# A change to a kernel

A Trainium2 kernel in raw Bass. Each change is traced through the code before it is run; then its result is given, and at the end why.

## The inputs

From the reference program:

~~~python
D_MODEL = 1024
BATCH = 1
SEQ = 512
DEPTH = 1
D_MIX = D_MODEL
D_A = D_MIX // 2
D_B = D_MIX - D_A
HEAD_A = 64
G_A = D_A // HEAD_A
HEAD_B = 64
H_B = D_B // HEAD_B
CHUNK = 128
DECAY_RANK = 64
ICLR_RANK = 64
LN_EPS = 1e-5
GN_EPS = 64e-5
ALPHA = (2 * DEPTH) ** 0.25
BETA = (8 * DEPTH) ** -0.25
N_COLS_A = 3 * D_A
N_COLS_B = 4 * D_B + DECAY_RANK + ICLR_RANK
N_COLS = N_COLS_A + N_COLS_B
DEPTH_2 = 2
CTX_LEN = 256
GRID_W = 64
N_MIXERS = 3
E_BRANCH = 2 * D_MODEL
MLA_HEADS = D_MODEL // 64
MLA_NOPE = 128
MLA_ROPE = 64
MLA_V = 128
MLA_WIDTH = MLA_HEADS * MLA_V
MLA_Q_RANK = D_MODEL // 4
MLA_KV_RANK = D_MODEL // 8
MLA_SPLITS = (MLA_Q_RANK, MLA_Q_RANK + MLA_KV_RANK, MLA_Q_RANK + MLA_KV_RANK + MLA_ROPE)
MLA_IN = MLA_Q_RANK + MLA_KV_RANK + MLA_ROPE + MLA_WIDTH
ROPE_BASE = 10000.0
Q_BLOCK = 128
S5_GROUP = 16
S5_GROUPS = E_BRANCH // S5_GROUP
S5_STATE = 64
S5_CHUNK = 128
DT_MIN = 0.001
DT_MAX = 0.1
CONV_WIDTH = 31
CONV_PAD = CONV_WIDTH // 2
def setup_inputs(seed=0):
    out = dict(first_inputs(seed))
    for name, value in second_inputs(seed + 1).items():
        if name != "x":
            out[name + "_2"] = value
    return out
def setup_inputs(seed=0):
    import zlib
    import numpy as np
    out = dict(_drawn_inputs(seed))
    spreads = {}
    factors = {'b_ada': 3.985,
     'ln_v_g': 8.0,
     'ln_v_b': 8.0,
     'b_spatial': 3.405,
     'w_up': 3.04,
     'k_k': 5.125,
     'k_a': 3.3,
     'gn_g': 7.695,
     'gn_b': 8.0,
     'ln_b': 2.761,
     'c_2': 2.767,
     'ctx_2': 8.0,
     'c_ctx_2': 8.0,
     'b_mod_2': 8.0,
     'mla_w_in_2': 2.946,
     'mla_q_norm_2': 8.0,
     'mla_kv_norm_2': 8.0,
     'mla_w_uq_2': 8.0,
     'mla_w_uk_2': 8.0,
     'mla_w_uv_2': 3.115,
     'mla_w_out_2': 3.155,
     's5_w_in_2': 4.412,
     's5_lam_re_2': 64.0,
     's5_lam_im_2': 64.0,
     's5_log_dt_2': 64.0,
     's5_b_re_2': 64.0,
     's5_b_im_2': 64.0,
     's5_c_re_2': 64.0,
     's5_c_im_2': 64.0,
     's5_d_2': 4.871,
     's5_w_glu_2': 4.421,
     's5_b_glu_2': 51.104,
     's5_w_out_2': 4.358}
    for name, (base, spread) in spreads.items():
        noise = np.random.default_rng([zlib.crc32(name.encode()), seed]).standard_normal(out[name].shape)
        drawn = base * np.exp(spread * noise) if base else spread * noise
        out[name] = __import__('jax').numpy.asarray(drawn.astype(out[name].dtype))
    for name, factor in factors.items():
        out[name] = (out[name] * factor).astype(out[name].dtype)
    return out
~~~

## The kernel

This version passes the check below. Parts that the changes do not touch are left out, as marked.

~~~python
import math
from contextlib import ExitStack
import numpy as np
import concourse.bass as bass
from concourse import mybir
ALU = mybir.AluOpType
ACT = mybir.ActivationFunctionType
AX = mybir.AxisListType
F32 = mybir.dt.float32
F32R = mybir.dt.float32r
P = 128
BANK = 512
# ... lines 13 to 18 left out
TT = T // P
D_A = D_B = D // 2
HEAD = 64
NPAIR = D_B // P
CHUNK = 64
NCHUNK = T // CHUNK
# ... lines 25 to 27 left out
LEVELS = 5
# ... lines 29 to 36 left out
GROUPS, STATE, GS = 128, 64, 16
PAIRS = GROUPS // 2
STEP = 8
C_LAT, C_CTX = T // STEP, CTX // STEP
C_ALL = C_CTX + C_LAT
TILE_PAIRS = PAIRS // KE
TPD = 2 * TILE_PAIRS
# ... lines 44 to 56 left out
CHUNK_MASKS = ["diag2_lower", "diag2_upper", "incl_upper", "strict_upper",
# ... lines 58 to 70 left out
def constants():
    r = np.arange(P)
    row, col = r[:, None], r[None, :]
    same = lambda n: row // n == col // n
# ... lines 75 to 80 left out
    t, u = row % CHUNK, np.arange(CHUNK)[None, :]
    near = lambda n: t // n == u // n
    masks["diag2_lower"] = near(2) & (u < t)
    masks["diag2_upper"] = near(2) & (t < u)
    masks["incl_upper"] = t <= u
    masks["strict_upper"] = t < u
    for level in range(1, LEVELS + 1):
        n = 2 ** level
        masks[f"level{level}"] = near(2 * n) & (t // n < u // n)
    out = {k: np.asarray(masks[k], np.float32) for k in MASKS + CHUNK_MASKS}
    out["reset"] = np.tile((np.arange(T) % CHUNK != 0).astype(np.float32), (P, 1))
# ... lines 92 to 102 left out
N_MASKS = len(MASKS) * P + len(CHUNK_MASKS) * CHUNK
# ... lines 104 to 137 left out
    def up(self, *step):
        self.value += 1
        if step:
            self.mark(*step)
        return self.value
def build(nc, io, known):
# ... lines 144 to 147 left out
    with memory:
        psum = memory.enter_context(nc.psum_tensor("psum", [P, 8, BANK], F32))
        pe_done = memory.enter_context(nc.semaphore("pe_done"))
        act_done = memory.enter_context(nc.semaphore("act_done"))
        dve_done = memory.enter_context(nc.semaphore("dve_done"))
# ... lines 153 to 155 left out
        pe_count, act_count = Count("pe", steps), Count("act", steps)
        dve_count, pool_count = Count("dve", steps), Count("pool", steps)
        def at(*step):
            who, count = known.get(step, ("pe", 1))
            return done[who], count
# ... lines 161 to 195 left out
        def sb(stack, name, shape):
            return stack.enter_context(nc.sbuf_tensor(name, [P] + shape, F32))
# ... lines 198 to 216 left out
        def mask(name):
            if name in CHUNK_MASKS:
                n = len(MASKS) * P + CHUNK_MASKS.index(name) * CHUNK
                return const[:, n:n + CHUNK]
            n = MASKS.index(name)
            return const[:, n * P:(n + 1) * P]
# ... lines 223 to 244 left out
        def bank(n, a=0, b=BANK):
            return psum[:, n, a:b]
        def flat(a, b):
            return psum[:, :, :].rearrange("p b n -> p (b n)")[:, a:b]
        def over(ap, n):
            return ap.unsqueeze(1).broadcast_to([P, n, ap.shape[-1]])
# ... lines 251 to 277 left out
        def add_rows_dve(dve, n, src):
# ... lines 279 to 282 left out
            src = src.rearrange("p (i v) -> p i v", v=2)
            if part in (2, 3):
                nc.vector.scalar_tensor_tensor(out=dst, in0=src, scalar=1.0, in1=bias, op0=ALU.add, op1=ALU.add).then_inc(dve_done, 1)
            else:
                nc.vector.tensor_tensor(dst, src, bias, ALU.add).then_inc(dve_done, 1)
            dve.wait_ge(dve_done, dve_count.up("vec", n, "added"))
        class LayerNorm:
# ... lines 290 to 296 left out
            def sums(self, b):
                return flat(b * BANK + T - self.tokens, b * BANK + T)
            def ones_product(self, b, src, start, stop):
                parts = [(flat(b * BANK, b * BANK + T), self.tokens - T, T)]
                if self.tokens > T:
                    parts = [(flat(b * BANK - CTX, b * BANK), 0, CTX)] + parts
                for o, a, n in parts:
                    ins = nc.tensor.matmul(o, mask("ones"), src[:, a:a + n], start=start, stop=stop)
# ... lines 305 to 320 left out
            def var_pe(self, pe):
                for k in (0, 1, 2, 3, 6, 4, 7):
# ... lines 323 to 326 left out
                    for q in range(4):
                        ins = nc.tensor.matmul(bank(self.var_bank, 0, self.quarter)[32 * q:32 * q + 32, :], mask("ones")[:, 0:32],
# ... lines 329 to 331 left out
            def spread_pe(self, pe):
                pe.wait_ge(*at(self.name, "rate"))
                edge = self.tokens - T
                for q in range(4):
                    a, b = q * self.quarter, (q + 1) * self.quarter
                    pick = mask("ident")[:, 32 * q:32 * q + 1].broadcast_to([P, P])
# ... lines 338 to 371 left out
            def out_act(self, act, k, dst, src):
                act.wait_ge(*at(self.name, "scaled", k))
                nc.scalar.activation(dst, src, ACT.Identity, bias=self.shift(k), scale=self.gain(k)).then_inc(act_done, 1)
                act.wait_ge(act_done, act_count.up(self.name, "out", k))
        def phase_end(engine, count, phase, mark=True):
# ... lines 377 to 557 left out
        up = sb(first, "up", [D_B])
# ... lines 559 to 639 left out
        def gmlp_norm(dve):
            v3 = vT[:, :, :].rearrange("p t (g d) -> p (t g) d", d=HEAD)
            s3 = vsq[:, :, :].rearrange("p t (g d) -> p (t g) d", d=HEAD)
            dve.wait_ge(*at("v_gelu"))
            nc.vector.tensor_reduce(vstat[:, 0, :], v3, AX.X, ALU.add).then_inc(dve_done, 1)
            dve.wait_ge(dve_done, dve_count.up())
            nc.vector.tensor_scalar(vstat[:, 1, :], vstat[:, 0, :], 1.0 / HEAD, None, ALU.mult).then_inc(dve_done, 1)
            dve.wait_ge(dve_done, dve_count.up())
            nc.vector.tensor_tensor(v3, v3, along(vstat[:, 1, :], HEAD), ALU.subtract).then_inc(dve_done, 1)
# ... lines 649 to 651 left out
            nc.vector.tensor_reduce(vstat[:, 2, :], s3, AX.X, ALU.add).then_inc(dve_done, 1)
# ... lines 653 to 656 left out
            nc.vector.tensor_tensor(v3, v3, along(vstat[:, 0, :], HEAD), ALU.mult).then_inc(dve_done, 1)
            dve.wait_ge(dve_done, dve_count.up())
            dve.wait_ge(gmlp_loaded, 16 * 4)
            nc.vector.tensor_tensor(vT[:, :, :], vT[:, :, :], over(lnv[:, 0, :], TT), ALU.mult).then_inc(dve_done, 1)
            dve.wait_ge(dve_done, dve_count.up())
            nc.vector.tensor_tensor(vT[:, :, :], vT[:, :, :], over(lnv[:, 1, :], TT), ALU.add).then_inc(dve_done, 1)
            dve.wait_ge(dve_done, dve_count.up("v_norm"))
        def v_std_act(act):
            act.wait_ge(*at("v_squares"))
            nc.scalar.activation(vstat[:, 3, :], vstat[:, 2, :], ACT.Sqrt, bias=eps[:, 0:1],
                                 scale=1.0 / HEAD).then_inc(act_done, 1)
# ... lines 668 to 722 left out
        def mixing_pe(pe, q):
# ... lines 724 to 728 left out
            for e in range(2):
                g = 2 * q + e
                for tt in range(TT):
                    ins = nc.tensor.matmul(psum[64 * e:64 * e + 64, 6 + q % 2, tt * P:(tt + 1) * P],
                                           vT[:, tt, g * HEAD:(g + 1) * HEAD], w_sp[:, g, :],
# ... lines 734 to 736 left out
        def mixing_dve(dve, q):
# ... lines 738 to 740 left out
            nc.vector.tensor_tensor(m3, bank(6 + q % 2).rearrange("p (t c) -> p t c", t=TT),
                                    over(b_sp[:, q, :], TT), ALU.add).then_inc(dve_done, 1)
# ... lines 743 to 749 left out
        rw = ExitStack()
        kscale = sb(rw, "kscale", [2, NPAIR])
        key_rate = sb(rw, "key_rate", [2, 2 * TT])
        a_cm = sb(rw, "a_cm", [T])
# ... lines 754 to 760 left out
        b_cm = sb(rw, "b_cm", [T])
        be_cm = sb(rw, "be_cm", [T])
        decay_eye = sb(rw, "decay_eye", [2, NCHUNK, HEAD])
        tms = [sb(rw, "tm_0", [TT, 4, P])]
        unit = {}
        for e in range(2):
            for name in ("AT", "AKT"):
                unit[name, e] = sb(rw, f"{name}_{e}", [TT, CHUNK])
            for name in ("ZZ", "UA", "AL"):
                unit[name, e] = sb(rw, f"{name}_{e}", [2, TT, CHUNK])
        tms.append(sb(rw, "tm_1", [TT, 4, P]))
        for e in range(2):
            unit["RBT", e] = sb(rw, f"RBT_{e}", [2, TT, CHUNK])
            unit["RKT", e] = sb(rw, f"RKT_{e}", [2, TT, CHUNK])
            unit["W", e] = sb(rw, f"W_{e}", [TT, P])
        r_read = sb(rw, "r_read", [T])
        carry = sb(rw, "carry", [NCHUNK, HEAD])
        inject = sb(rw, "inject", [NCHUNK, HEAD])
        states = sb(rw, "states", [NCHUNK, HEAD])
        gn_sq = sb(rw, "gn_sq", [T])
        gn_rate = sb(rw, "gn_rate", [2, 2 * TT])
        DECAY = -math.exp(-0.5)
        def half(e):
            return slice(64 * e, 64 * e + 64)
        def tt4(ap):
            return ap.rearrange("p (t c) -> p t c", t=TT)
        def by_parity(ap):
            return ap.rearrange("p (t o c) -> p o t c", o=2, c=CHUNK)
        def chunks_by_parity(ap):
            return ap.rearrange("p (t o) c -> p o t c", o=2)
        def two_banks(b, a):
            return psum[:, b:b + 2, a:a + TT * CHUNK].rearrange("p o (t c) -> p o t c", t=TT)
        def X(e, a=0, n=TT * CHUNK):
            return bank(e, a, a + n)
        def Y(e, a=0, n=TT * CHUNK):
            return bank(2 + e, a, a + n)
        def loop_batches(i):
            return [FIRST_GATE + 3 * i + j for j in range(3)]
        def rwkv_start_dve(dve):
            nc.vector.tensor_scalar(kscale[:, 0, :], col("k_a"), -1.0, 1.0, ALU.mult, ALU.add).then_inc(dve_done, 1)
            dve.wait_ge(dve_done, dve_count.up("kscale"))
        def rwkv_start_act(act):
            nc.scalar.activation(wdad[0:64, :], wdad[0:64, :], ACT.Tanh).then_inc(act_done, 1)
            act.wait_ge(act_done, act_count.up("tanh_wd"))
        def gate_silu_act(act):
            for q in range(NPAIR):
                nc.scalar.activation(rkvg[:, 12 + q, :], rkvg[:, 12 + q, :], ACT.Silu).then_inc(act_done, 1)
                act.wait_ge(act_done, act_count.up("gn", "gate", q))
        def prep_raw_pe(pe, q):
            if q == 0:
                pe.wait_ge(*at("tanh_wd"))
                pe.wait_ge(up_loaded, 16)
                pe.wait_ge(*at("mixed", 3))
            else:
                pe.wait_ge(*at("rw", q - 1, "bonus"))
                pe.wait_ge(*at("rw", q - 1, "tm", TT - 1))
            cs = slice(q * P, (q + 1) * P)
            nc.tensor.matmul(bank(6), up[0:64, cs], wdad[0:64, :], start=True, stop=True).then_inc(pe_done, 1)
            pe_count.up("rw", q, "w_raw")
            nc.tensor.matmul(bank(7), up[64:128, cs], wdad[64:128, :], start=True, stop=True).then_inc(pe_done, 1)
            pe_count.up("rw", q, "a_raw")
        def head_sums_pe(out, src):
            for tt in range(TT):
                ins = nc.tensor.matmul(out[:, 2 * tt:2 * tt + 2], src[:, tt * P:(tt + 1) * P], mask("block_ones")[:, 0:P:HEAD],
                                       start=True, stop=True)
            return ins
        def spread_pe(out, rate):
            for tt in range(TT):
                for e in range(2):
                    ins = nc.tensor.matmul(out[half(e), tt * P:(tt + 1) * P],
                                           rate[:, 2 * tt + e:2 * tt + e + 1].broadcast_to([P, HEAD]), mask("ident"),
# ... lines 832 to 844 left out
        def prep_rk_sum_pe(pe, q):
            pe.wait_ge(*at("rw", q, "rk"))
            pe.wait_ge(*at("rw", q, "rate"))
            nc.tensor.matmul(bank(7), mask("block_ones"), tmp[:, :], start=True, stop=True).then_inc(pe_done, 1)
            pe_count.up("rw", q, "rk_sum")
        def prep_turn_pe(pe, q, tt):
# ... lines 851 to 858 left out
            for n, src in enumerate((a_cm[:, ts], be_cm[:, ts], ke_cm[:, ts], rkvg[:, 8 + q, ts])):
                ins = nc.tensor.transpose(bank(6 + tt % 2, n * P, (n + 1) * P), src, mask("ident"))
# ... lines 861 to 881 left out
        def prep_exp_act(act, q, part):
            act.wait_ge(*at("rw", q, "G"))
            if part == 0:
                nc.scalar.activation(a_cm[:, :], a_cm[:, :], ACT.Exp, scale=DECAY).then_inc(act_done, 1)
# ... lines 886 to 893 left out
        def prep_tm_act(act, q, tt):
# ... lines 895 to 897 left out
            nc.scalar.activation(tms[q % 2][:, tt, :, :], bank(6 + tt % 2).rearrange("p (n c) -> p n c", n=4),
# ... lines 899 to 906 left out
        def prep_decays_dve(dve, q):
            nc.vector.tensor_tensor(a_cm[:, :], g_cm[:, :], be_cm[:, :], ALU.subtract).then_inc(dve_done, 1)
            dve_count.up()
            g3 = g_cm[:, :].rearrange("p (c t) -> p c t", t=CHUNK)
            nc.vector.tensor_tensor(ke_cm[:, :].rearrange("p (c t) -> p c t", t=CHUNK),
                                    g3[:, :, CHUNK - 1:CHUNK].broadcast_to([P, NCHUNK, CHUNK]), g3,
# ... lines 913 to 933 left out
        def prep_operands_dve(dve, q, part):
            v = nc.vector
            r_ = rkvg[:, q, :]
            if part == 0:
                dve.wait_ge(*at("rw", q, "exp_nG"))
                v.scalar_tensor_tensor(out=a_cm[:, :], in0=kk[:, :], scalar=-1.0, in1=a_cm[:, :],
                                       op0=ALU.mult, op1=ALU.mult).then_inc(dve_done, 1)
                dve_count.up()
                v.tensor_tensor(b_cm[:, :], b_rate[:, :], k_cm[:, :], ALU.mult).then_inc(dve_done, 1)
# ... lines 943 to 952 left out
                dve.wait_ge(dve_done, dve_count.up("rw", q, "operands"))
        def prep_bonus_dve(dve, q):
            dve.wait_ge(*at("rw", q, "rk_sum"))
            nc.vector.tensor_tensor(rkvg[:, 4 + q, :], bank(7), rkvg[:, 8 + q, :], ALU.mult).then_inc(dve_done, 1)
            dve.wait_ge(dve_done, dve_count.up("rw", q, "bonus"))
        def prep_decay_eye_dve(dve, q):
            ends = g_cm[:, :].rearrange("p (c t) -> p c t", t=CHUNK)[:, :, CHUNK - 1:CHUNK]
            nc.vector.tensor_tensor(decay_eye[:, q % 2, :, :], over(mask("dup")[:, 0:HEAD], NCHUNK),
                                    ends.broadcast_to([P, NCHUNK, HEAD]), ALU.mult).then_inc(dve_done, 1)
            dve.wait_ge(dve_done, dve_count.up("rw", q, "decay_eye"))
        def products_pe(pe, q):
            pe.wait_ge(*at("rw", q, "operands"))
            pe.wait_ge(*at("rw", q, "tm", TT - 1))
            if q > 0:
                pe.wait_ge(*at("rw", q - 1, "r_read_copied"))
# ... lines 968 to 997 stand in the diff
                ZZ, AL, AKT = unit["ZZ", e], unit["AL", e], unit["AKT", e]
                if level == 1:
                    pe.wait_ge(*at("rw", q, "AT_copied", e))
                    pe.wait_ge(*at("rw", q, "RKT_masked", e))
                    pe.wait_ge(*at("rw", q, "Z0", e))
                else:
                    pe.wait_ge(*at("rw", q, ("Z", level - 1), e))
                if level == 2:
                    pe.wait_ge(*at("rw", q, ("U_copied", 1), e))
# ... lines 1007 to 1013 stand in the diff
                ZZ, UA = unit["ZZ", e], unit["UA", e]
                if level == 1:
# ... lines 1016 to 1024 stand in the diff
                ZZ, UA = unit["ZZ", e], unit["UA", e]
                pe.wait_ge(*at("rw", q, ("Z", LEVELS), e))
                pe.wait_ge(*at("rw", q, ("U_copied", LEVELS), e))
                for tt in range(TT):
                    for part in range(2):
                        for odd in range(2):
                            h = half(odd)
                            src = tms[q % 2][h, tt, 0, half(e)] if part == 0 else UA[h, 1, tt, :]
                            ins = nc.tensor.matmul(psum[h, 2 + e, tt * P + part * HEAD:tt * P + (part + 1) * HEAD], ZZ[h, 1, tt, :], src,
                                                   start=True, stop=True)
                ins.then_inc(pe_done, 1)
                pe_count.up("rw", q, "W", e)
        def chunk_maps_pe(pe, q):
            tm = tms[q % 2]
            for e in range(2):
                pe.wait_ge(*at("rw", q, "W_copied", e))
            for tt in range(TT):
                for odd in range(2):
                    h = half(odd)
                    for e in range(2):
                        ins = nc.tensor.matmul(psum[half(e), odd, tt * CHUNK:(tt + 1) * CHUNK], unit["W", e][h, tt, 0:HEAD],
                                               unit["RBT", e][h, q % 2, tt, :], start=True, stop=True)
            ins.then_inc(pe_done, 1)
            pe_count.up("rw", q, "r_read")
            for tt in range(TT):
                for odd in range(2):
                    h = half(odd)
                    for e in range(2):
                        nc.tensor.matmul(psum[half(e), 2 + odd, tt * HEAD:(tt + 1) * HEAD], unit["W", e][h, tt, 0:HEAD],
                                         tm[h, tt, 1, half(e)], start=True, stop=True)
                for part in range(2):
                    for odd in range(2):
                        h = half(odd)
                        for e in range(2):
                            lhs, rhs = ((tm[h, tt, 1, half(e)], unit["W", e][h, tt, HEAD:P]),
                                        (tm[h, tt, 2, half(e)], tm[h, tt, 3, half(e)]))[part]
                            ins = nc.tensor.matmul(psum[half(e), 2 + odd, 256 + tt * HEAD:256 + (tt + 1) * HEAD], lhs, rhs,
                                                   start=(part == 0), stop=(part == 1))
            ins.then_inc(pe_done, 1)
            pe_count.up("rw", q, "chunks")
        def at_act(act, q):
            for e in range(2):
                act.wait_ge(*at("rw", q, "products"))
                nc.scalar.activation(unit["AT", e][:, :, :], tt4(Y(e)), ACT.Copy).then_inc(act_done, 1)
                act_count.up("rw", q, "AT_copied", e)
        def u_act_(act, q, level):
            for e in range(2):
                act.wait_ge(*at("rw", q, ("U", level), e))
                if level == 2:
                    nc.scalar.activation(unit["UA", e][:, :, :, :], bank(2 + e).rearrange("p (a t c) -> p a t c", a=2, t=TT),
                                         ACT.Copy).then_inc(act_done, 1)
                else:
                    nc.scalar.activation(unit["UA", e][:, 0, :, :], tt4(Y(e)), ACT.Copy).then_inc(act_done, 1)
                act.wait_ge(act_done, act_count.up("rw", q, ("U_copied", level), e))
        def w_act_(act, q):
            for e in range(2):
                act.wait_ge(*at("rw", q, "W", e))
                nc.scalar.activation(unit["W", e][:, :, :], tt4(Y(e, 0, BANK)), ACT.Copy).then_inc(act_done, 1)
                act_count.up("rw", q, "W_copied", e)
        def inject_act(act, q):
            act.wait_ge(*at("rw", q, "carry"))
            nc.scalar.activation(chunks_by_parity(inject[:, :, :]), two_banks(2, 256), ACT.Copy).then_inc(act_done, 1)
            act_count.up("rw", q, "inject")
        def rwkv_unit_pool(pool, q):
            for level in range(1, LEVELS + 1):
                for e in range(2):
                    pool.wait_ge(*at("rw", q, "AT_copied", e))
                    if level > 2:
                        pool.wait_ge(*at("rw", q, ("U", level - 2), e))
                    nc.gpsimd.tensor_tensor(unit["AL", e][:, level % 2, :, :], unit["AT", e][:, :, :],
                                            over(mask(f"level{level}"), TT), ALU.mult).then_inc(pool_done, 1)
                    pool.wait_ge(pool_done, pool_count.up("rw", q, ("AL", level), e))
        def z0_dve(dve, q):
            v = nc.vector
            dve.wait_ge(*at("rw", q, "products"))
            for e in range(2):
                Z = unit["ZZ", e][:, 0, :, :]
                v.tensor_tensor(Z, tt4(X(e)), over(mask("diag2_lower"), TT), ALU.mult).then_inc(dve_done, 1)
                dve.wait_ge(dve_done, dve_count.up())
                v.tensor_tensor(Z, Z, over(mask("dup")[:, 0:CHUNK], TT), ALU.add).then_inc(dve_done, 1)
                dve_count.up("rw", q, "Z0", e)
                v.tensor_tensor(unit["RBT", e][:, q % 2, :, :], tt4(X(e, 256)), over(mask("incl_upper"), TT), ALU.mult).then_inc(dve_done, 1)
# ... lines 1107 to 1120 stand in the diff
                dve.wait_ge(*at("rw", q, "AKT"))
                v.tensor_tensor(unit["AKT", e][:, :, :], tt4(X(e)), over(mask("strict_upper"), TT), ALU.mult).then_inc(dve_done, 1)
                dve.wait_ge(dve_done, dve_count.up("rw", q, "AKT_masked", e))
        def dz_dve(dve, q, level):
            for e in range(2):
                dve.wait_ge(*at("rw", q, ("dZ", level), e))
                if level < LEVELS:
                    ZZ = unit["ZZ", e][:, :, :, :]
                    nc.vector.tensor_tensor(ZZ, bank(e).rearrange("p (a t c) -> p a t c", a=2, t=TT), ZZ, ALU.add).then_inc(dve_done, 1)
                else:
                    ZT = unit["ZZ", e][:, 1, :, :]
                    nc.vector.tensor_tensor(ZT, tt4(X(e, 256)), ZT, ALU.add).then_inc(dve_done, 1)
                dve.wait_ge(dve_done, dve_count.up("rw", q, ("Z", level), e))
        def chunk_maps_dve(dve, q):
            v = nc.vector
            dve.wait_ge(*at("rw", q, "r_read"))
            v.tensor_tensor(by_parity(r_read[:, :]), two_banks(0, 0), by_parity(rkvg[:, q, :]), ALU.add).then_inc(dve_done, 1)
            dve_count.up("rw", q, "r_read_copied")
            if q > 0:
                gn_rate_dve(dve, q - 1)
            dve.wait_ge(*at("rw", q, "chunks"))
            v.tensor_tensor(chunks_by_parity(carry[:, :, :]), two_banks(2, 0), chunks_by_parity(decay_eye[:, q % 2, :, :]),
                            ALU.add).then_inc(dve_done, 1)
            dve.wait_ge(dve_done, dve_count.up("rw", q, "carry"))
        def state_at(rows, c):
            return inject[rows, 0, :] if c == 1 else states[rows, c, :]
        def state_pe(pe, q, c):
            if c == 1:
                pe.wait_ge(*at("rw", q, "inject"))
                if q > 0:
                    pe.wait_ge(*at("gn", q - 1, "scaled"))
            else:
                pe.wait_ge(*at("rw", q, "state", c))
            for e in range(2):
                ins = nc.tensor.matmul(psum[half(e), 4, c * HEAD:(c + 1) * HEAD], carry[half(e), c, :], state_at(half(e), c),
# ... lines 1156 to 1158 left out
        def state_dve_(dve, q, c):
            dve.wait_ge(*at("rw", q, "state_mm", c))
            nc.vector.tensor_tensor(states[:, c + 1, :], bank(4, c * HEAD, (c + 1) * HEAD), inject[:, c, :],
                                    ALU.add).then_inc(dve_done, 1)
            dve.wait_ge(dve_done, dve_count.up("rw", q, "state", c + 1))
        def y_pe_(pe, q, last_batch):
            pe.wait_ge(*at("rw", q, "state", NCHUNK - 1))
            pe.wait_ge(*at("vec", last_batch, "added"))
            tm = tms[q % 2]
            for tt in range(TT):
                for part in range(2):
                    for odd in range(2):
                        h = half(odd)
                        for e in range(2):
                            lhs, rhs = ((unit["W", e][h, tt, HEAD:P], unit["RBT", e][h, q % 2, tt, :]),
                                        (tm[h, tt, 3, half(e)], unit["RKT", e][h, q % 2, tt, :]))[part]
                            ins = nc.tensor.matmul(psum[half(e), 4 + odd, tt * CHUNK:(tt + 1) * CHUNK], lhs, rhs,
# ... lines 1176 to 1178 left out
            for c in range(1, NCHUNK):
                tt, odd = divmod(c, 2)
                for e in range(2):
                    ins = nc.tensor.matmul(psum[half(e), 4 + odd, tt * CHUNK:(tt + 1) * CHUNK], state_at(half(e), c),
                                           r_read[half(e), c * CHUNK:(c + 1) * CHUNK],
# ... lines 1184 to 1190 left out
        def gn_sum_pe(pe, q):
            pe.wait_ge(*at("rw", q, "y_copied"))
            nc.tensor.matmul(bank(4), mask("block_ones"), rkvg[:, q, :], start=True, stop=True).then_inc(pe_done, 1)
# ... lines 1194 to 1202 left out
        def gn_centre_dve(dve, q):
            y = rkvg[:, q, :]
            dve.wait_ge(*at("gn", q, "sum"))
            nc.vector.scalar_tensor_tensor(out=y, in0=bank(4), scalar=-1.0 / HEAD, in1=y, op0=ALU.mult, op1=ALU.add).then_inc(dve_done, 1)
# ... lines 1207 to 1211 left out
        def gn_std_act(act, q):
            act.wait_ge(*at("gn", q, "ss"))
            nc.scalar.activation(gn_rate[:, 0, :], bank(5, 0, 2 * TT), ACT.Sqrt, bias=eps[:, 1:2], scale=1.0 / HEAD).then_inc(act_done, 1)
# ... lines 1215 to 1251 left out
        def vec_add_dve(dve, n):
            src = vec_bank(n, P, P + 8)
            if n >= FIRST_MOD:
                add_rows_dve(dve, n, src)
# ... lines 1256 to 1258 left out
            nc.vector.tensor_tensor(ada[:, a:a + FOUR], src[:, 0:8:2], col("b_ada")[:, a:a + FOUR], ALU.add).then_inc(dve_done, 1)
# ... lines 1260 to 1262 left out
            for tt in range(TT):
                prep_turn_pe(pe, 0, tt)
        def rwkv_first_act(act):
            for tt in range(TT):
                prep_tm_act(act, 0, tt)
        def rwkv_first_dve(dve):
            prep_bonus_dve(dve, 0)
            prep_decay_eye_dve(dve, 0)
        def rwkv_pe(pe, i):
            prep, scan, batches = i + 1 < NPAIR, i > 0, loop_batches(i)
            n0, n1 = batches[0:2]
            products_pe(pe, i)
            if i > 0:
                vec_turn_pe(pe, n0 - 1)
            if prep:
# ... lines 1278 to 1286 stand in the diff
                state_pe(pe, i - 1, 2)
            if prep:
                prep_k_ss_pe(pe, i + 1)
            dz_pe(pe, i, 1)
            if scan:
                state_pe(pe, i - 1, 3)
            vec_rows_pe(pe, n0, LATE)
            u_pe(pe, i, 2)
            if prep:
                prep_k_spread_pe(pe, i + 1)
            dz_pe(pe, i, 2)
            if scan:
                state_pe(pe, i - 1, 4)
            vec_turn_pe(pe, n0)
            u_pe(pe, i, 3)
            if scan:
# ... lines 1303 to 1541 left out
        def both(b):
            return flat((b + 1) * BANK - CTX, (b + 1) * BANK + T)
        def parts_of(b):
            return [(flat((b + 1) * BANK - CTX, (b + 1) * BANK), 0, CTX), (flat((b + 1) * BANK, (b + 1) * BANK + T), CTX, T)]
# ... lines 1546 to 1710 left out
        def mla_in_pe(pe):
            for m in range(CTX_AHEAD, 20):
# ... lines 1713 to 1729 left out
                if m == 6:
                    pe.wait_ge(*at("kv_sq"))
                    for o, a, n in parts_of(6):
                        ins = nc.tensor.matmul(o, mask("ones"), sq3[:, 0, a:a + n], start=True, stop=True)
                    ins.then_inc(pe_done, 1)
                    pe_count.up("kv_ss")
                if m == 9:
                    pe.wait_ge(*at("q_sq", 1))
                    pe.wait_ge(*at("kv_std"))
                    for o, a, n in parts_of(6):
                        for i in range(2):
                            ins = nc.tensor.matmul(o, mask("ones"), (sq3[:, 1, a:a + n], h2q[:, a:a + n])[i],
# ... lines 1742 to 1744 left out
                if m == 12:
                    pe.wait_ge(*at("kr_rotated"))
                    pe.wait_ge(*at("q_std"))
                    nc.tensor.matmul(bank(6), mask("dup"), q_pos[:, 0, :], start=True, stop=True)
                    nc.tensor.matmul(bank(7, 0, CTX), mask("dup"), kr[:, 0:CTX], start=True, stop=True).then_inc(pe_done, 1)
                    pe_count.up("kr_sum")
                if m == 15:
                    pe.wait_ge(*at("ckv_normed"))
                    pe.wait_ge(*at("kr_copied"))
                    for i in range(6):
                        ins = nc.tensor.transpose(bank(6 + i // 3, (i % 3) * P, (i % 3 + 1) * P),
                                                  ckv[:, i * P:(i + 1) * P], mask("ident"))
# ... lines 1757 to 1785 left out
        def s5_rest_of_turn_dve(dve, angle, turns):
            s5_ts(dve, turns, angle, 1 / (2 * math.pi), MAGIC, ALU.mult, ALU.add)
            s5_ts(dve, turns, turns, MAGIC, None, ALU.subtract)
            for part in TURN_PARTS:
                nc.vector.scalar_tensor_tensor(out=angle, in0=turns, scalar=-part, in1=angle, op0=ALU.mult, op1=ALU.add).then_inc(dve_done, 1)
# ... lines 1791 to 1860 left out
        def parameter_load(engine, what, m, dst, loaded):
            src = io["bc"][m][:, 2:4, :, :] if what == "c" else io["bc"][m][:, 0:2, :, :]
            engine.dma_start(dst[m % 2].rearrange("p (r t i) -> p r t i", r=2, i=GS), src).then_inc(loaded[m % 2], 16)
# ... lines 1864 to 1928 left out
        def angle_pool(pool, m):
            turns = angle_out[m % 2].rearrange("p (t c) -> p t c", c=C_ALL)
# ... lines 1931 to 1936 left out
            nc.gpsimd.tensor_tensor(turns, steps_taken.unsqueeze(1).broadcast_to(shape),
                                    turn8[:, tile_cols(m)].unsqueeze(2).broadcast_to(shape), ALU.mult).then_inc(pool_done, 1)
            pool.wait_ge(pool_done, pool_count.up())
            nc.gpsimd.tensor_scalar(whole, turns, MAGIC, None, ALU.add).then_inc(pool_done, 1)
# ... lines 1941 to 1943 left out
            nc.gpsimd.tensor_tensor(turns, turns, whole, ALU.subtract).then_inc(pool_done, 1)
# ... lines 1945 to 2087 left out
        def mla_in_act(act):
# ... lines 2089 to 2092 left out
            for m in range(20):
# ... lines 2094 to 2098 left out
                src = both(mla_bank(m))
                if m < 2:
                    nc.scalar.activation(qn[:, m, :], src, ACT.Copy).then_inc(act_done, 1)
                    act.wait_ge(act_done, act_count.up("mla_in", "evac", m))
                elif m == 2:
                    nc.scalar.activation(ckv[:, :], src, ACT.Copy).then_inc(act_done, 1)
                    act.wait_ge(act_done, act_count.up("mla_in", "evac", m))
                elif m == 3:
                    nc.scalar.activation(q_nope[:, :], src, ACT.Copy).then_inc(act_done, 1)
# ... lines 2108 to 2114 left out
                else:
                    nc.scalar.activation(gate2[:, m - 4, :], src, ACT.Silu).then_inc(act_done, 1)
# ... lines 2117 to 2133 left out
        def mla_in_dve(dve):
# ... lines 2135 to 2146 left out
            for m in range(CTX_AHEAD + 3, 20):
# ... lines 2148 to 2177 left out
                if m == 17:
                    dve.wait_ge(*at("ckv_turned"))
                    v.tensor_copy(ckv_tm[:, :, :].rearrange("p (b k) c -> p b k c", b=2),
                                  psum[:, 6:8, 0:3 * P].rearrange("p b (k c) -> p b k c", k=3)).then_inc(dve_done, 1)
# ... lines 2182 to 2193 left out
        def rows_of(u):
            return slice(HEAD * (u % 2), HEAD * (u % 2) + HEAD)
# ... lines 2196 to 2209 left out
        def head_pe(pe, h, first=None):
# ... lines 2211 to 2247 left out
            def turn(n):
                u = n % UNITS
                if n >= 1 and u != 1:
                    pe.wait_ge(*at("pt", n - 1))
                if u == 0 and n // UNITS + 1 < HEADS:
                    pe.wait_ge(*at("folded", n // UNITS + 1))
                pe.wait_ge(*at("normed", n))
                for k in range(2 if u < 2 else 6):
                    b = 6 + (u if u < 2 else k // 3)
                    ins = nc.tensor.transpose(bank(b, (k % 3) * P, (k % 3 + 1) * P),
                                              prob_of(n)[:, k * P:(k + 1) * P], mask("ident"))
                ins.then_inc(pe_done, 1)
                pe_count.up("turned", n)
# ... lines 2261 to 2276 left out
            def project(hh, what):
# ... lines 2278 to 2306 left out
                else:
                    for part in range(2):
# ... lines 2309 to 2311 left out
                        for k in range(2):
                            left = w[:, 256 + k * P + part * ROPE:256 + k * P + (part + 1) * ROPE]
                            for j in range(2):
                                ins = mm(psum[64 * j:64 * j + 64, part, 0:TILES], left, token_half(qn[:, k, :], j),
# ... lines 2316 to 2327 left out
            if h == HEADS:
                turn(UNITS * h - 2)
                mla_out_steps_pe(pe, 0, 3, 6)
                turn(UNITS * h - 1)
# ... lines 2332 to 2338 left out
            if h > 0:
                turn(n - 2)
                scores(0)
            project(h + 1, "fold")
            if h > 0:
                turn(n - 1)
# ... lines 2345 to 2347 left out
            turn(n)
            turn(n + 1)
            scores(4, between=h - 1 if h > 0 else None)
            turn(n + 2)
            project(h + 1, "abs")
            turn(n + 3)
# ... lines 2354 to 2356 left out
        def softmax_dve(dve, n):
            v = nc.vector
            dve.wait_ge(*at("scores", n))
            v.tensor_reduce(sm[:, n % 3, 0:1], scores_of(n), AX.X, ALU.max).then_inc(dve_done, 1)
# ... lines 2361 to 2379 left out
        def pt_act(act, n):
# ... lines 2381 to 2388 left out
            else:
                dst = pt_lat[:, :, (u - 2) * P:(u - 1) * P].rearrange("p (b k) c -> p b k c", b=2)
                nc.scalar.activation(dst, psum[:, 6:8, 0:3 * P].rearrange("p b (k c) -> p b k c", k=3),
                                     ACT.Copy).then_inc(act_done, 1)
                act.wait_ge(act_done, act_count.up("pt", n))
        def proj_act(act, what, h):
# ... lines 2395 to 2397 left out
            if what == "fold":
                nc.scalar.activation(folded[:, :, :], psum[:, 6:8, 3 * P:4 * P], ACT.Copy).then_inc(act_done, 1)
# ... lines 2400 to 2525 left out
        def mla_out_at(m):
            return (((m + 1) % 2) * 2 + 1) * BANK - HALF
        def mla_out_part(m, a, b):
            return flat(mla_out_at(m) + a, mla_out_at(m) + b)
# ... lines 2530 to 2730 left out
        def eye_dve(dve):
            nc.vector.tensor_reduce(eye[:, :], mask("ident").rearrange("p (b i) -> p i b", i=GS), AX.X, ALU.add).then_inc(dve_done, 1)
# ... lines 2733 to 2778 left out
        def u_act(act, m):
# ... lines 2780 to 2784 left out
            src = both(u_bank(m)).rearrange("p (s c) -> p s c", s=STEP)
            nc.scalar.activation(u_cm[m % 2][:, :, 0:C_ALL], src, ACT.Copy).then_inc(act_done, 1)
            act_count.up()
            nc.scalar.activation(u_cm[m % 2][:, :, C_ALL:C_ALL + C_CTX], src[:, :, 0:C_CTX], ACT.Copy).then_inc(act_done, 1)
# ... lines 2789 to 2801 left out
        def u_load_sync(sp, m, h):
            sp.wait_ge(u_stored[m % 2], 16 * (m // 2 + 1))
            src = io["u"][m % 2].rearrange("s (i g) c -> (s i) g c", g=GS // 2)
            sp.dma_start(u_t[:, m % 2, 4 * h:4 * h + 4, :], src[:, 4 * h:4 * h + 4, :]).then_inc(u_loaded[h][m % 2], 16)
# ... lines 2806 to 2862 left out
        def turn_pe(pe, n):
# ... lines 2864 to 2872 left out
            for e in range(2):
                for ri in range(2):
                    j = 2 * e + ri
                    powers = b_pow[:, m % 2, ri, 2 * pair + e, :, :] if m < KE - 1 else b_pow_last(ri)[:, 2 * pair + e, :, :]
                    ins = nc.tensor.transpose(bank(TURN_BANK, j * P, (j + 1) * P), powers.rearrange("p s i -> p (s i)"), mask("ident"))
# ... lines 2878 to 2890 left out
        def decay_act(act, q):
# ... lines 2892 to 2895 left out
            for g in range(4):
                nc.scalar.activation(decay[q % 2][:, g, 1:C_ALL], mask("ones")[:, 1:C_ALL], ACT.Copy,
# ... lines 2898 to 2905 left out
        def x_pe(pe, q):
# ... lines 2907 to 2915 left out
            for pair in range(2):
                for e in range(2):
                    g = 2 * pair + e
                    for ri in range(2):
                        for d in range(2):
                            ins = nc.tensor.matmul(psum[half(d), X_BANKS[ri], g * C_ALL:(g + 1) * C_ALL],
# ... lines 2922 to 2925 left out
        def state_dve(dve, q, between=None):
# ... lines 2927 to 2931 left out
            x = psum[:, X_BANKS[0]:X_BANKS[1] + 1, 0:4 * C_ALL].rearrange("p r (g c) -> p r g c", c=C_ALL)
# ... lines 2933 to 2965 left out
        def y_pe(pe, q):
# ... lines 2967 to 2970 left out
            for pair in range(2):
                out = [psum[half(e), Y_BANK, pair * P:(pair + 1) * P] for e in range(2)]
# ... lines 2973 to 2984 left out
        def y_act(act, q):
# ... lines 2986 to 2990 left out
            for e in range(2):
                nc.scalar.activation(turned[:, h, e, :, :, :], psum[half(e), Y_BANK, 0:2 * P].rearrange("p (a t i) -> p a t i", a=2, t=STEP),
                                     ACT.Copy).then_inc(act_done, 1)
                act_count.up("s5", "y_tm", q)
        def y_turn_pe(pe, m):
# ... lines 2996 to 2999 left out
            for s in range(STEP):
                ins = nc.tensor.transpose(bank(Y_TURN_BANK, s * C_LAT, (s + 1) * C_LAT), y_tm[0:C_LAT, s, :], mask("ident")[0:C_LAT, 0:C_LAT])
# ... lines 3002 to 3127 left out
        HALF_T = T // 2
# ... lines 3129 to 3207 left out
        cs, u2, c12 = sig[:, 0, :], sig[:, 1, 0:HALF_T], sig[:, 1, HALF_T:T]
# ... lines 3209 to 3313 left out
        def glu_sig_act(act, i):
            act.wait_ge(*at("glu_c22", i))
            nc.scalar.activation(cs, cs, ACT.Sigmoid, bias=col("b_glu", KE + i)).then_inc(act_done, 1)
# ... lines 3317 to 3346 left out
        def glu_out_dve(dve, i):
# ... lines 3348 to 3352 left out
            nc.vector.tensor_tensor(cs[:, 0:HALF_T], cs[:, 0:HALF_T], p1, ALU.mult).then_inc(dve_done, 1)
            dve_count.up("glu_a", i)
            nc.vector.scalar_tensor_tensor(out=cs[:, HALF_T:T], in0=c12, scalar=col("b_glu", i), in1=cs[:, HALF_T:T],
                                           op0=ALU.add, op1=ALU.mult).then_inc(dve_done, 1)
            dve.wait_ge(dve_done, dve_count.up())
            nc.vector.tensor_tensor(gates[:, i, :], gates[:, i, :], cs, ALU.mult).then_inc(dve_done, 1)
# ... lines 3359 to 3362 left out
        def glu_dve(dve):
            for i in range(KE):
# ... lines 3365 to 3400 left out
                combine_dve(dve, "glu_u3", i, cs[:, HALF_T:T], product_of(i, 5), u2, ALU.add)
                combine_dve(dve, "glu_c21", i, cs[:, 0:HALF_T], product_of(i, 2), cs[:, HALF_T:T], ALU.add)
                combine_dve(dve, "glu_c22", i, cs[:, HALF_T:T], product_of(i, 1), cs[:, HALF_T:T], ALU.add)
# ... lines 3404 to 3473 left out
        def c_pow_sync(sp, m, h):
            groups = slice(4 * h, 4 * h + 4)
            src = io["c_pow"][m].rearrange("p (r t s i) -> p r t s i", r=2, t=TPD, i=GS)
            for_group = lambda ap: ap[:, :, groups, :, :].rearrange("p r t s i -> p r (t s i)")
            sp.dma_start(for_group(c_pow[:, m % 2, :, :, :, :]), for_group(src)).then_inc(c_pow_ready[m % 2], 16)
        def table_sync(sp, m, h):
            groups = slice(4 * h, 4 * h + 4)
            src = io["table"][m].rearrange("p (r t c) -> p r t c", r=2, t=TPD)
            sp.dma_start(table[:, m % 2, :, groups, :], src[:, :, groups, :]).then_inc(table_ready[h][m % 2], 16)
# ... lines 3483 to 3786 left out
def program(nc, shapes, known):
    io = {name: nc.dram_tensor(f"in_{name}", shape, F32, kind="ExternalInput").ap() for name, shape in shapes.items()}
    io["lags"] = nc.dram_tensor("lags", (2, 8, GS, 240), F32, kind="Internal").ap()
    io["u"] = nc.dram_tensor("u_channels", (2, STEP, P, C_CTX + C_ALL), F32, kind="Internal").ap()
    io["x_kept"] = nc.dram_tensor("x_kept", (P, KD, T), F32, kind="Internal").ap()
    io["y"] = nc.dram_tensor("y_tiles", (KE, P, T), F32, kind="Internal").ap()
    for name, floats in (("c_pow", N_C_POW), ("b_pow", N_B_POW), ("angle", N_TABLE // 2), ("table", N_TABLE), ("b_bar", N_B)):
        io[name] = nc.dram_tensor(f"made_{name}", (KE, P, floats), F32, kind="Internal").ap()
    io["out"] = nc.dram_tensor("outT", OUT_SHAPE, F32, kind="ExternalOutput").ap()
# ... lines 3796 to 3807 left out
~~~

## The check

Each version is built for the chip and then run in the instruction-level simulator with its race detector on. The run must end, and the outputs must be finite and agree with the reference within bounds. A version can fail by a data race, a semaphore race, a deadlock, NaN or inf, wrong values, a read of memory that it has not written, or a refusal by the build. The simulator fills memory that was never written with NaN and refuses most reads of bytes that still belong to an earlier tile.

## Change 1, to the kernel above

~~~diff
--- before.py
+++ after.py
@@ -968,30 +968,46 @@
                 pe.wait_ge(*at("rw", q - 1, "inject"))
             r_ = rkvg[:, q, :]
             for b, lhs, rhs in ((0, a_cm, b_cm), (2, b_cm, a_cm)):
-                product_pe(b, 0, lhs, rhs).then_inc(pe_done, 1)
+                product_pe(b, 0, lhs, rhs, crossed=True).then_inc(pe_done, 1)
                 pe_count.up()
             for b, lhs, rhs in ((0, b_cm, r_), (2, k_cm, r_)):
                 product_pe(b, 256, lhs, rhs).then_inc(pe_done, 1)
                 pe_count.up("rw", q, "products")
-        def product_pe(b, a, lhs, rhs):
+        def product_pe(b, a, lhs, rhs, crossed=False):
             for c in range(NCHUNK):
                 tt, odd = divmod(c, 2)
                 cs = slice(c * CHUNK, (c + 1) * CHUNK)
                 for e in range(2):
-                    ins = nc.tensor.matmul(psum[half(odd), b + e, a + tt * CHUNK:a + (tt + 1) * CHUNK], lhs[half(e), cs], rhs[half(e), cs],
+                    to = half(1 - odd if crossed else odd)
+                    ins = nc.tensor.matmul(psum[to, b + e, a + tt * CHUNK:a + (tt + 1) * CHUNK], lhs[half(e), cs], rhs[half(e), cs],
                                            start=True, stop=True)
             return ins
-        def akt_pe(pe, q):
+        def at_natural_pe(pe, q):
             for e in range(2):
                 pe.wait_ge(*at("rw", q, "Z0", e))
                 pe.wait_ge(*at("rw", q, "RBT_masked", e))
+            product_pe(0, 0, b_cm, a_cm).then_inc(pe_done, 1)
+            pe_count.up("rw", q, "AT_natural")
+        def akt_pe(pe, q):
+            for e in range(2):
+                pe.wait_ge(*at("rw", q, "ZT_masked", e))
             product_pe(0, 0, k_cm, a_cm).then_inc(pe_done, 1)
             pe_count.up("rw", q, "AKT")
+        def turn(b, a, tt, lhs, rhs, crossed=False):
+            for odd in range(2):
+                to = half(1 - odd if crossed else odd)
+                ins = nc.tensor.matmul(psum[to, b, a + tt * CHUNK:a + (tt + 1) * CHUNK], lhs(half(odd), tt), rhs(half(odd), tt),
+                                       start=True, stop=True)
+            return ins
+        def crossed_turn(b, a, tt, lhs, rhs):
+            return turn(b, a, tt, lhs, rhs, crossed=True)
         def turns(b, a, lhs, rhs):
             for tt in range(TT):
-                for odd in range(2):
-                    ins = nc.tensor.matmul(psum[half(odd), b, a + tt * CHUNK:a + (tt + 1) * CHUNK], lhs(half(odd), tt), rhs(half(odd), tt),
-                                           start=True, stop=True)
+                ins = turn(b, a, tt, lhs, rhs)
+            return ins
+        def crossed_turns(b, a, lhs, rhs):
+            for tt in range(TT):
+                ins = crossed_turn(b, a, tt, lhs, rhs)
             return ins
         def u_pe(pe, q, level):
             for e in range(2):
@@ -1007,7 +1023,7 @@
                     pe.wait_ge(*at("rw", q, "AKT_masked", e))
                     turns(2 + e, 256, lambda h, tt: AKT[h, tt, :], lambda h, tt: tms[q % 2][h, tt, 3, half(e)])
                 pe.wait_ge(*at("rw", q, ("AL", level), e))
-                turns(2 + e, 0, lambda h, tt: AL[h, level % 2, tt, :], lambda h, tt: ZZ[h, 0, tt, :]).then_inc(pe_done, 1)
+                crossed_turns(2 + e, 0, lambda h, tt: AL[h, level % 2, tt, :], lambda h, tt: ZZ[h, 0, tt, :]).then_inc(pe_done, 1)
                 pe_count.up("rw", q, ("U", level), e)
         def dz_pe(pe, q, level):
             for e in range(2):
@@ -1016,9 +1032,11 @@
                     pe.wait_ge(*at("rw", q, "AKT_masked", e))
                     pe.wait_ge(*at("rw", q, "ZT0", e))
                 pe.wait_ge(*at("rw", q, ("U_copied", level), e))
-                if level < LEVELS:
-                    turns(e, 0, lambda h, tt: ZZ[h, 1, tt, :], lambda h, tt: UA[h, 0, tt, :])
-                turns(e, 256, lambda h, tt: UA[h, 0, tt, :], lambda h, tt: ZZ[h, 1, tt, :]).then_inc(pe_done, 1)
+                for tt in range(TT):
+                    if level < LEVELS:
+                        crossed_turn(e, 0, tt, lambda h, tt: ZZ[h, 1, tt, :], lambda h, tt: UA[h, 0, tt, :])
+                    ins = turn(e, 256, tt, lambda h, tt: UA[h, 0, tt, :], lambda h, tt: ZZ[h, 1, tt, :])
+                ins.then_inc(pe_done, 1)
                 pe_count.up("rw", q, ("dZ", level), e)
         def w_pe_(pe, q):
             for e in range(2):
@@ -1107,14 +1125,17 @@
                 dve.wait_ge(dve_done, dve_count.up("rw", q, "RBT_masked", e))
         def zt0_dve(dve, q):
             v = nc.vector
+            dve.wait_ge(*at("rw", q, "AT_natural"))
+            for e in range(2):
+                v.tensor_tensor(unit["ZZ", e][:, 1, :, :], tt4(X(e)), over(mask("diag2_upper"), TT), ALU.mult).then_inc(dve_done, 1)
+                dve_count.up("rw", q, "ZT_masked", e)
             for e in range(2):
                 dve.wait_ge(*at("rw", q, "AT_copied", e))
                 v.tensor_tensor(unit["RKT", e][:, q % 2, :, :], tt4(Y(e, 256)), over(mask("incl_upper"), TT), ALU.mult).then_inc(dve_done, 1)
                 dve_count.up("rw", q, "RKT_masked", e)
             for e in range(2):
                 ZT = unit["ZZ", e][:, 1, :, :]
-                v.tensor_tensor(ZT, unit["AT", e][:, :, :], over(mask("diag2_upper"), TT), ALU.mult).then_inc(dve_done, 1)
-                dve.wait_ge(dve_done, dve_count.up())
+                dve.wait_ge(*at("rw", q, "ZT_masked", e))
                 v.tensor_tensor(ZT, ZT, over(mask("dup")[:, 0:CHUNK], TT), ALU.add).then_inc(dve_done, 1)
                 dve_count.up("rw", q, "ZT0", e)
             for e in range(2):
@@ -1278,9 +1299,10 @@
                 prep_raw_pe(pe, i + 1)
             if i > 1:
                 gn_spread_pe(pe, i - 2)
-            akt_pe(pe, i)
+            at_natural_pe(pe, i)
             if scan:
                 state_pe(pe, i - 1, 1)
+            akt_pe(pe, i)
             vec_rows_pe(pe, n0, EARLY, *([("vec", n0 - 1, "added")] if n0 > FIRST_GATE else []))
             u_pe(pe, i, 1)
             if scan:
~~~

### Trace

1. The diff by hunk.
   - `products_pe`: the two A products (banks 0/1 and 2/3, columns 0:256) become `crossed=True`.
   - `product_pe`: the output half becomes `1 - odd` when crossed.
   - New `at_natural_pe`: banks 0/1, columns 0:256, one `pe_done` increment.
   - `akt_pe`: now waits `ZT_masked`.
   - New `turn`, `crossed_turn`, `crossed_turns`.
   - `u_pe`: the AL×Z product into banks 2/3 is crossed.
   - `dz_pe`: crossed (columns 0:256) and straight (256:512) products are interleaved per `tt` in bank e.
   - `zt0_dve`: `ZZ[:,1]` is made from PSUM banks 0/1 instead of from `AT`.
   - `rwkv_pe`: `at_natural_pe`, then `state_pe(i-1,1)`, then `akt_pe`.

2. Placement of A and A^T. For chunk c=0 (tt 0, odd 0), the crossed write goes to partitions 64:128; c=1 goes to 0:64; c=7 (tt 3, odd 1) to 0:64 at columns 192:256. All four pairs fill both halves. `z0_dve` multiplies `tt4(X(e))` by `diag2_lower`. The masks use `row % CHUNK`, and `dup` is applied as a per-half identity in the same form as before, so swapped halves see the same mask. `ZZ[:,0]`, `AT` and `AL` are therefore stored crossed.

3. Is U natural? `crossed_turns` reads `AL[h]` and `ZZ[h,0]` at h=half(0), which hold the odd chunk, and writes half(1). The odd chunk lands at 64:128, its natural half. `UA[:,0]` is natural.

4. Is dZ consistent? `crossed_turn` takes `ZZ[h,1]` (natural, from `product_pe(0, 0, b_cm, a_cm)` uncrossed) and `UA[h,0]` (natural), and writes the other half, matching the crossed `ZZ[:,0]`. The straight `turn` writes natural columns 256:512, matching `ZZ[:,1]`. `dz_dve` adds elementwise. At level 5 only the straight product runs and `tt4(X(e, 256))` reads only it. `w_pe_` reads `ZZ[h,1]` and `UA[h,1]`, the latter from natural AKT and `tms`. The algebra holds at levels 1, 3 and 5.

5. Bank 0/1 reuse against the Vector engine. `at_natural_pe` waits `Z0` and `RBT_masked` for both e, after both reads of X. `zt0_dve` waits `AT_natural`; `akt_pe` waits `ZT_masked` for both e; `AKT_masked` precedes `dz_pe`. While akt writes banks 0/1, the RKT masking reads banks 2/3. These accesses are ordered.

6. `ZZ[:,1]` rewrite. Its last reader is `w_pe_` of the previous q, earlier on TensorE. The Trainium skill, page "TensorE: Matmul & The Clock Gate", says matmuls start and complete in program order, so the later `AT_natural` increment covers it. The in-place add waits `ZT_masked` first, closing the Vector read-after-write. Increments and `up` calls match one for one, and both new names are marked before the finished `known` table is used.

7. Could the moved `state_pe(i-1, 1)` stall? It waits `inject` and, for q>0, `("gn", q-1, "scaled")`, and now stands ahead of `akt_pe`, which `zt0_dve` needs. A cycle would require the Vector queue to issue that "scaled" work after `zt0_dve`. The order of the Vector queue in the loop is left out, so no finding is placed here. `at_natural_pe` itself needs only `z0_dve`, which waits `products`.

8. Legality of the tiles. Operands of each matmul share a start half (0 or 64), output starts are 0 or 64, both legal. Output is 64 fp32 columns inside one bank. The name `turn` at build level is shadowed only locally in `head_pe`.

9. Two TensorE writes in one bank. `product_pe` keeps row half e tied to bank b+e, so each bank sees one row tile whatever the crossing. The old `turns` tied row half to output half: rows 0:64 wrote quadrants 0–1 and rows 64:128 wrote quadrants 2–3. Does the new `dz_pe` keep either tie? For e=0, tt=0, level 1, all in bank 0:
   - M1: rows 0:64 → partitions 64:128, columns 0:64.
   - M2: rows 64:128 → partitions 0:64, columns 0:64.
   - M3: rows 0:64 → partitions 0:64, columns 256:320.
   - M4: rows 64:128 → partitions 64:128, columns 256:320.
   M2 and M3 are different row tiles, same bank, same quadrants. M1 and M4 likewise. No wait stands between them; `ins.then_inc` comes only after tt=3.

10. Does queue order save it? In-order start and completion still permits overlap: the same skill page gives starts about 4 ns apart on distinct tiles. The Trainium skill's PSUM page states that different row tiles may not access one bank at the same time, that software must synchronise them, and that such writes into one bank × quadrant raised the collision error at 4 or more fp32 columns. Here each has 64 columns. Disjoint columns do not help, because the collision goes by bank and quadrant. It recurs at tt=1, 2 and 3, for both e, for levels 1 to 4. At level 5 only the straight products remain.

11. The same in `u_pe` at level 2. `turns(2 + e, 256, ...)` ends with rows 64:128 → partitions 64:128. The next write, in `crossed_turns(2 + e, 0, ...)`, is rows 0:64 → partitions 64:128 of the same bank. The intervening wait on `("AL", level)` is on the Pool's count and does not wait for the earlier matmul to finish. In the printed older code, `chunk_maps_pe` keeps row half `odd` tied to bank `odd` or `2 + odd`. In `y_pe_` the lines between its two row arrangements are left out.

12. Weighing. Values, slots and semaphore counts trace clean, and the deadlock question in step 7 rests on unseen lines. The unordered row-tile writes in `dz_pe` level 1 occur on every pass and are met first. Whether the check models TensorE against itself is the remaining doubt; a PSUM bank conflict report is the expected outcome.

Verdict before the run: it fails with a data race (chance of passing: 38 in 100).

### Result

The version failed with a data race.

~~~text
PsumBankConflict: PSUM bank conflict (core 0): PE WRITE(psum) and the earlier PE WRITE(psum) both use PSUM bank 0, partitions 0-31, and nothing orders them: the earlier instruction is PE instruction #1028 and engine PE is only synchronized with PE instructions through #1014. PSUM collision: two Tensor Engine matmuls from different row tiles (stationary operands at SBUF partitions 64 and 0, tiling mode 64x64) write the same PSUM bank quadrant (partitions 0-63 and 0-63) without ordering. The PE array runs different row tiles of one tiling mode concurrently; on trn2 this is NRT error 1004 (PSUM_COLLISION) at 4 or more fp32 columns per matmul and silently wrong sums at 1-2 columns.
Prior Instruction I-2325 :  PE Matmult out=[dt.float32@psum_set:[[4096, 64], [1, 64]]] in=[dt.float32@UA_0_set+32768:[[512, 64], [1, 64]], dt.float32@ZZ_0_set+33024:[[512, 64], [1, 64]]] start_tensor_calc=True stop_tensor_calc=True tile_size=(64, 64) tile_position=(64, 0) 
Current Instruction I-2326 :  PE Matmult out=[dt.float32@psum_set+256:[[4096, 64], [1, 64]]] in=[dt.float32@ZZ_0_set+256:[[512, 64], [1, 64]], dt.float32@UA_0_set:[[512, 64], [1, 64]]] start_tensor_calc=True stop_tensor_calc=True tile_size=(64, 64) tile_position=(0, 0) 
~~~

## Trying a fix

Step 9 found it: I-2325 is its M2 (row tile 64, column 0) and I-2326 its M3 (row tile 0, column 256), both in bank 0, partitions 0-63, with PE synchronized only through #1014. The level-2 slip of step 11 in `u_pe` is mended too.

~~~diff
--- before.py
+++ after.py
@@ -1022,5 +1022,6 @@
                     pe.wait_ge(*at("rw", q, ("U_copied", 1), e))
                     pe.wait_ge(*at("rw", q, "AKT_masked", e))
-                    turns(2 + e, 256, lambda h, tt: AKT[h, tt, :], lambda h, tt: tms[q % 2][h, tt, 3, half(e)])
+                    turns(2 + e, 256, lambda h, tt: AKT[h, tt, :], lambda h, tt: tms[q % 2][h, tt, 3, half(e)]).then_inc(pe_done, 1)
+                    pe.wait_ge(pe_done, pe_count.up())
                 pe.wait_ge(*at("rw", q, ("AL", level), e))
                 crossed_turns(2 + e, 0, lambda h, tt: AL[h, level % 2, tt, :], lambda h, tt: ZZ[h, 0, tt, :]).then_inc(pe_done, 1)
@@ -1033,9 +1034,8 @@
                     pe.wait_ge(*at("rw", q, "ZT0", e))
                 pe.wait_ge(*at("rw", q, ("U_copied", level), e))
-                for tt in range(TT):
-                    if level < LEVELS:
-                        crossed_turn(e, 0, tt, lambda h, tt: ZZ[h, 1, tt, :], lambda h, tt: UA[h, 0, tt, :])
-                    ins = turn(e, 256, tt, lambda h, tt: UA[h, 0, tt, :], lambda h, tt: ZZ[h, 1, tt, :])
-                ins.then_inc(pe_done, 1)
+                if level < LEVELS:
+                    crossed_turns(e, 0, lambda h, tt: ZZ[h, 1, tt, :], lambda h, tt: UA[h, 0, tt, :]).then_inc(pe_done, 1)
+                    pe.wait_ge(pe_done, pe_count.up())
+                turns(e, 256, lambda h, tt: UA[h, 0, tt, :], lambda h, tt: ZZ[h, 1, tt, :]).then_inc(pe_done, 1)
                 pe_count.up("rw", q, ("dZ", level), e)
         def w_pe_(pe, q):
~~~

Each wait on `pe_done` completes one row arrangement before the other enters its bank: crossed before straight in `dz_pe`, straight before crossed in `u_pe`. Every new increment has its `up()`, so later counts shift together. The waits count only earlier matmuls and cannot block themselves. The remaining risks are the left-out Vector order around the moved `state_pe(i - 1, 1)`, which could deadlock, and an unseen early writer of `b_cm`, now read later. Chance of passing: 80 in 100.

The patched version passed the check.

The pass confirms the split in `dz_pe`; the wait in `u_pe` was not tested alone, and the patched version was not run on a chip. Neither risk that the forecast drew from left-out lines, a deadlock or an early write of `b_cm`, appeared. It is a cure: real completion waits order the row tiles. It gives up the interleaving per `tt` and the overlap of crossed with straight products.

## Why change 1 failed

The Trainium skill's PSUM page decides it: two row tiles of one tiling mode may not write one bank × quadrant at once, and software must order them. The old `turns` sent each row half to its own partitions, so its quadrants never met the other row tile. A chip can meet this fault too: the page reports error 1004 at 4 or more fp32 columns per matmul, and these have 64.

The trace in hindsight. The verdict was right. Steps 9 and 10 decided it, and both hold. The result settles step 12's doubt whether the check sets TensorE against itself. Step 7's possible deadlock rested on left-out Vector lines; the patched version keeps that order in `rwkv_pe` and ran through. Step 11 rightly named a second place, in `u_pe` at level 2, but the failing run stopped before reporting it, so no run shows that fault by itself. Step 11 also left the gap in `y_pe_` open; the change does not touch it.

To carry over. When a change moves matmul outputs in PSUM or reorders the matmuls, list for the TensorE writes that no completion wait or drain separates, neighbouring or not, the operand's start row, the tiling mode, the bank and the output quadrants. When two row tiles of one tiling mode write one bank quadrant, the later write must be ordered after the earlier one's completion, even at disjoint columns.
